# A change to a kernel

A Trainium2 kernel in raw Bass for eight cores. Each change is traced through the code before it is run; then its result is given, and at the end why.

## The inputs

From the reference program:

~~~python
D_MODEL = 1024
BATCH = 8
SEQ = 2048
DEPTH = 1
DEC_BATCH = 128
DEC_SEQ = 1
PAST_LEN = 16384
PAGE_SIZE = 128
POOL_WINDOWS = (2, 4, 8, 16)
N_POOL_GROUPS = len(POOL_WINDOWS)
POOL_WIDTH = D_MODEL // 2
POOL_GROUP = POOL_WIDTH // N_POOL_GROUPS
POOL_STATE = max(POOL_WINDOWS) - 1
GMLP_WIDTH = D_MODEL // 2
N_GMLP_GROUPS = 4
GMLP_GROUP = GMLP_WIDTH // N_GMLP_GROUPS
CHUNK = 128
D_FF = -(-8 * D_MODEL // (3 * 256)) * 256
IN_WIDTH = POOL_WIDTH + 2 * GMLP_WIDTH + 2 * D_MODEL
EPS = 1e-6
kernel_name = "pool_gmlp_gated_hybrid_step"
def setup_inputs(seed: int = 0) -> dict:
    key = jax.random.key(seed)
    ks = jax.random.split(key, 20)
    f32 = jnp.float32
    def nrm(k, shape, scale):
        return jax.random.normal(k, shape, f32) * scale
    def gain(k, shape):
        return 1.0 + 0.02 * jax.random.normal(k, shape, f32)
    return {
        "x_prompt": nrm(ks[0], (BATCH, SEQ, D_MODEL), 1.0),
        "x_sample": nrm(ks[1], (DEC_BATCH, DEC_SEQ, D_MODEL), 1.0),
        "state_pool": nrm(ks[2], (DEPTH, DEC_BATCH, POOL_STATE, POOL_WIDTH), 1.0),
        "w_in": nrm(ks[3], (DEPTH, D_MODEL, IN_WIDTH), D_MODEL ** -0.5),
        "g_mix": gain(ks[4], (DEPTH, D_MODEL)),
        "w_pool": nrm(ks[5], (DEPTH, N_POOL_GROUPS, POOL_GROUP, POOL_GROUP), POOL_GROUP ** -0.5),
        "s_pool": gain(ks[6], (DEPTH, POOL_WIDTH)),
        "w_s": nrm(ks[7], (DEPTH, N_GMLP_GROUPS, CHUNK, CHUNK), CHUNK ** -0.5),
        "b_s": gain(ks[8], (DEPTH, N_GMLP_GROUPS, CHUNK)),
        "g_v": gain(ks[9], (DEPTH, GMLP_WIDTH)),
        "w_pool_out": nrm(ks[10], (DEPTH, POOL_WIDTH, D_MODEL), POOL_WIDTH ** -0.5),
        "w_gmlp_out": nrm(ks[11], (DEPTH, GMLP_WIDTH, D_MODEL), GMLP_WIDTH ** -0.5),
        "w_out": nrm(ks[12], (DEPTH, D_MODEL, D_MODEL), D_MODEL ** -0.5),
        "g_ffn": gain(ks[13], (DEPTH, D_MODEL)),
        "w_gate": nrm(ks[14], (DEPTH, D_MODEL, D_FF), D_MODEL ** -0.5),
        "w_up": nrm(ks[15], (DEPTH, D_MODEL, D_FF), D_MODEL ** -0.5),
        "w_down": nrm(ks[16], (DEPTH, D_FF, D_MODEL), D_FF ** -0.5),
        "g_final": gain(ks[17], (D_MODEL,)),
    }
~~~

## The kernel

This version passes the check below. Parts that the changes do not touch are left out, as marked.

~~~python
import numpy as np
from contextlib import ExitStack
import concourse.bass as bass
import concourse.mybir as mybir
from concourse.bass_utils import run_bass_kernel_spmd
F32 = mybir.dt.float32
BF16 = mybir.dt.bfloat16
AF = mybir.ActivationFunctionType
ALU = mybir.AluOpType
D = 1024
DFF = 2816
NF = DFF // 128
SEQ = 2048
NSMP = 16
NCORES = 8
TPS = 1024
NSUP = SEQ // TPS
TW = TPS + NSMP
EPS = 1e-6
NSLOT = 4
SLOT_ELEMS = 4096
NBANK = 8
ENGS = ('sp', 'pool', 'act', 'dve', 'pe')
class Prog:
    def __init__(self):
        self.streams = {e: [] for e in ENGS}
        self.seq = {e: 0 for e in ENGS}
        self.waited = {e: {} for e in ENGS}
        self.lw = {}
        self.rd = {}
        self.dcnt = {}
    def _deps(self, eng, reads, writes):
        deps = []
        for r in reads:
            t = self.lw.get(r)
            if t is not None:
                deps.append(t)
        for w in writes:
            t = self.lw.get(w)
            if t is not None:
                deps.append(t)
            deps.extend(self.rd.get(w, ()))
        need = {}
        for (sk, val, peng) in deps:
            if peng == 'pe' and eng == 'pe':
                continue
            if self.waited[eng].get(sk, 0) >= val:
                continue
            if need.get(sk, 0) < val:
                need[sk] = val
        for sk, val in need.items():
            self.waited[eng][sk] = val
        return list(need.items())
    def _commit(self, tok, reads, writes):
        for r in reads:
            self.rd.setdefault(r, []).append(tok)
        for w in writes:
            self.lw[w] = tok
            self.rd[w] = []
    def op(self, eng, fn, reads=(), writes=()):
        waits = self._deps(eng, reads, writes)
        self.seq[eng] += 1
        sk = 'E_' + eng
        tok = (sk, self.seq[eng], eng)
        self._commit(tok, reads, writes)
        self.streams[eng].append((waits, fn, sk, 1))
        return tok
    def dma(self, q, fn, sk, reads=(), writes=()):
        waits = self._deps(q, reads, writes)
        self.dcnt[sk] = self.dcnt.get(sk, 0) + 16
        tok = (sk, self.dcnt[sk], None)
        self._commit(tok, reads, writes)
        self.streams[q].append((waits, fn, sk, 16))
        return tok
    def wait_all(self, eng, sks):
        waits = [(sk, self.dcnt[sk]) for sk in sks if self.dcnt.get(sk, 0) > 0]
        self.streams[eng].append((waits, None, None, 0))
    def sem_keys(self):
        keys = ['E_' + e for e in ('pool', 'act', 'dve', 'pe')]
        keys += sorted(self.dcnt.keys())
        return keys
    def run(self, eng, e, sems):
        for (waits, fn, sk, inc) in self.streams[eng]:
            for (wk, val) in waits:
                e.wait_ge(sems[wk], val)
            if fn is None:
                continue
            ins = fn(e)
            ins.then_inc(sems[sk], inc)
def build_nc():
    nc = bass.Bass("TRN2", target_bir_lowering=False)
    def din(name, shape):
        return nc.dram_tensor(name, list(shape), F32, kind="ExternalInput").ap()
    def dout(name, shape):
        return nc.dram_tensor(name, list(shape), F32, kind="ExternalOutput").ap()
    xp = din("xp", [SEQ, D])
    xs = din("xs", [NSMP, D])
    st = din("st", [NSMP * 15, 512])
    w_in = din("w_in", [D, 3584])
    g_mix = din("g_mix", [1, D])
    w_pool = din("w_pool", [4, 128, 128])
    s_pool = din("s_pool", [1, 512])
    w_s = din("w_s", [4, 128, 128])
    b_s = din("b_s", [1, 512])
    g_v = din("g_v", [1, 512])
    w_po = din("w_po", [512, D])
    w_go = din("w_go", [512, D])
    w_out = din("w_out", [D, D])
    g_ffn = din("g_ffn", [1, D])
    w_gate = din("w_gate", [D, DFF])
    w_up = din("w_up", [D, DFF])
    w_down = din("w_down", [DFF, D])
    g_fin = din("g_fin", [1, D])
    c_ident = din("c_ident", [128, 128])
    c_mask = din("c_mask", [128, 128])
    c_invcnt = din("c_invcnt", [128, 64])
    c_sel = din("c_sel", [120, 128])
    yp = dout("yp", [SEQ, D])
    ys = dout("ys", [NSMP, D])
    npp = dout("npp", [15, 512])
    nps = dout("nps", [NSMP, 15, 512])
    nvs = dout("nvs", [NSMP, 512])
    win_v = w_in.rearrange("(k p) m -> p k m", p=128)
    wpo_v = w_po.rearrange("(k p) m -> p k m", p=128)
    wgo_v = w_go.rearrange("(k p) m -> p k m", p=128)
    wout_v = w_out.rearrange("(k p) m -> p k m", p=128)
    wgate_v = w_gate.rearrange("(k p) m -> p k m", p=128)
    wup_v = w_up.rearrange("(k p) m -> p k m", p=128)
    wdown_v = w_down.rearrange("(f p) m -> p f m", p=128)
    st3 = st.rearrange("(b k) c -> b k c", k=15)
    es = ExitStack()
    with es:
        def sb(name, shape, dt):
            return es.enter_context(nc.sbuf_tensor(name, list(shape), dt))
        def ps(name, shape, dt):
            return es.enter_context(nc.psum_tensor(name, list(shape), dt))
        xbuf = sb("xbuf", [128, 9, D], F32)
        hT = sb("hT", [128, 8, TW], BF16)
        ovl = sb("ovl", [128, 25408], BF16)
        AB = sb("AB", [128, 2, 16 + TPS], F32)
        shr = sb("shr", [128, 2 * (16 + TPS)], F32)
# ... lines 142 to 146 left out
        AB_RES = [('ab', a_, k_) for a_ in range(2) for k_ in ('h', 0, 1, 2)]
        SHR_RES = ['t1', 't2'] + [('gab', a_, b_) for a_ in range(2) for b_ in range(2)]
        xstage_res = [AB_RES, AB_RES, SHR_RES, SHR_RES]
        ring = sb("ring", [128, NSLOT, SLOT_ELEMS], BF16)
        gmix_rep = sb("gmix_rep", [128, D], F32)
        gffn_rep = sb("gffn_rep", [128, D], F32)
        gfin_rep = sb("gfin_rep", [128, D], F32)
        gv_rep = sb("gv_rep", [128, 512], F32)
        ident_f = sb("ident_f", [128, 128], F32)
        ident_b = sb("ident_b", [128, 128], BF16)
        mask_f = sb("mask_f", [128, 128], F32)
        invcnt = sb("invcnt", [128, 4, 16], F32)
        sel = sb("sel", [120, 2, 4, 16], F32)
        stb = sb("stb", [120, 2, 512], F32)
        spT = sb("spT", [128, 4], F32)
        w00rep = sb("w00rep", [128, 4], F32)
        b0rep = sb("b0rep", [128, 4], F32)
        wpool_b = sb("wpool_b", [128, 4, 128], BF16)
        ws_nat = sb("ws_nat", [128, 4, 128], BF16)
        wsT = sb("wsT", [128, 4, 128], BF16)
        bs_rep = sb("bs_rep", [128, 4, 128], BF16)
        mhalf = sb("mhalf", [128, 1], F32)
        NCOL = 96
        ss = sb("ss", [128, NCOL], F32)
        ms = sb("ms", [128, NCOL], F32)
        rs = sb("rs", [128, NCOL], F32)
        halo = sb("halo", [128, 4, 16], F32)
        aTs = sb("aTs", [128, 4, 16], F32)
        stmp = sb("stmp", [128, 16], F32)
        tmp16 = sb("tmp16", [128, 16], F32)
        hb = sb("hb", [128, 2, D], BF16)
        junk = sb("junk", [128, 2, D], BF16)
        ftmp = sb("ftmp", [128, 2, 512], F32)
        gab = shr[:, 0:2048].rearrange("p (a b c) -> p a b c", a=2, b=2)
        vout = sb("vout", [16, 512], F32)
        nppbuf = sb("nppbuf", [16, 512], F32)
        npsbuf = sb("npsbuf", [16, 512], F32)
        o = 0
        pooled = ovl[:, o:o + 4 * TW].rearrange("p (g t) -> p g t", g=4); o += 4 * TW
        paT = ovl[:, o:o + 4 * TW].rearrange("p (g t) -> p g t", g=4); o += 4 * TW
        vtok = ovl[:, o:o + 9 * 512].rearrange("p (n c) -> p n c", n=9); o += 9 * 512
        sgT = ovl[:, o:o + 4 * TW].rearrange("p (g t) -> p g t", g=4); o += 4 * TW
        mergedT = ovl[:, o:o + 8 * TW].rearrange("p (g t) -> p g t", g=8); o += 8 * TW
        assert o <= 25408
        actT = ovl[:, 0:NF * TW].rearrange("p (f t) -> p f t", f=NF)
        PS = [ps("ps%d" % i, [128, 512], F32) for i in range(NBANK)]
        PSB = [p[:, :].bitcast(BF16).rearrange("p (k t) -> p k t", k=8) for p in PS]
        P = Prog()
        state = {'bank': 0, 'col': 0, 'hb': 0, 'ft': 0, 'ga': 0, 'cp': 0, 'jk': 0, 'yb': 0}
        held = set()
        def bank():
            while True:
                b = state['bank']
                state['bank'] = (b + 1) % NBANK
                if b not in held:
                    return b
        def newcol():
            c = state['col']
            state['col'] += 1
            assert c < NCOL
            return c
        def nxt(key, n):
            v = state[key]
            state[key] = (v + 1) % n
            return v
        def slot_view(slot, off, k, m):
            return ring[:, slot, off:off + k * m].rearrange("p (k m) -> p k m", k=k)
        blocks = []
        carry = {}
        for s in range(NSUP):
            for cb in (2, 0, 1):
                blocks.append([(0, 8, 512, win_v[:, :, cb * 512:(cb + 1) * 512])])
            for q in range(4):
                blocks.append([(0, 8, 256, win_v[:, :, 1536 + q * 256:1536 + (q + 1) * 256]),
                               (2048, 8, 256, win_v[:, :, 2560 + q * 256:2560 + (q + 1) * 256])])
                blocks.append([(0, 4, 256, wpo_v[:, :, q * 256:(q + 1) * 256]),
                               (1024, 4, 256, wgo_v[:, :, q * 256:(q + 1) * 256])])
            for half in range(2):
                blocks.append([(0, 8, 512, wout_v[:, :, half * 512:(half + 1) * 512])])
            for j in range(NF // 2):
                blocks.append([(0, 8, 256, wgate_v[:, :, j * 256:(j + 1) * 256]),
                               (2048, 8, 256, wup_v[:, :, j * 256:(j + 1) * 256])])
            for (f0, nf) in ((0, 6), (6, 8), (14, 8)):
                for half in range(2):
                    blocks.append([(0, nf, 512, wdown_v[:, f0:f0 + nf, half * 512:(half + 1) * 512])])
        rstate = {'issued': 0, 'next': 0}
        def ring_issue(j):
            slot = j % NSLOT
            for pi, (off, k, m, src) in enumerate(blocks[j]):
                dst = slot_view(slot, off, k, m)
                P.dma('pool',
                      (lambda e, dst=dst, src=src: e.dma_start(out=dst, in_=src)),
                      'w%d' % slot, reads=(), writes=[('ring', slot, pi)])
            fin = ('w%d' % slot, P.dcnt['w%d' % slot], None)
            for pi in range(len(blocks[j])):
                P.lw[('ring', slot, pi)] = fin
            rstate['issued'] = j + 1
        def ring_next():
            j = rstate['next']
            rstate['next'] += 1
            assert j < rstate['issued']
            slot = j % NSLOT
            return j, slot, [('ring', slot, 0), ('ring', slot, 1)]
        def ring_release(j):
            if j + NSLOT < len(blocks):
                assert rstate['issued'] == j + NSLOT
                ring_issue(j + NSLOT)
        cres = []
        def cdma(q, dst, src, res, noncontig=False, own=None):
            def fn(e, dst=dst, src=src):
                if noncontig:
                    with nc.allow_non_contiguous_dma(reason="tiny constant"):
                        return e.dma_start(out=dst, in_=src)
                return e.dma_start(out=dst, in_=src)
            if own is not None:
                P.dma(q, fn, own, reads=(), writes=[res])
                return
            sk = {'sp': 'cst', 'act': 'csta', 'pool': 'cstp'}[q]
            P.dma(q, fn, sk, reads=(), writes=[res])
            cres.append((sk, res))
        def xload(sidx, slot):
            R = 128 if slot < 8 else NSMP
            src = xp[sidx * TPS + slot * 128:sidx * TPS + (slot + 1) * 128, :] if slot < 8 else xs[:, :]
            P.dma('sp', (lambda e: e.dma_start(out=xbuf[:R, slot, :], in_=src)),
                  'x%d' % slot, reads=(), writes=[('x', slot, 0), ('x', slot, 1)])
        cdma('act', gmix_rep[:, :], g_mix[0:1, :].partition_broadcast(128), 'gmix', own='c_gmix')
        for slot in range(4):
            xload(0, slot)
        cdma('pool', ident_b[:, :], c_ident[:, :], 'ident_b', own='c_idb')
        for slot in range(4, 9):
            xload(0, slot)
        cdma('act', ident_f[:, :], c_ident[:, :], 'ident_f')
        cdma('act', mask_f[:, :], c_mask[:, :], 'mask_f')
        cdma('act', invcnt[:, :, :], c_invcnt.rearrange("p (g t) -> p g t", g=4), 'invcnt')
        cdma('act', sel[:, :, :, :], c_sel.rearrange("p (h g t) -> p h g t", h=2, g=4), 'sel')
        cdma('act', stb[:, 0, :], st[0:120, :], 'stb')
        cdma('act', stb[:, 1, :], st[120:240, :], 'stb1')
        cdma('sp', spT[:, :], s_pool.rearrange("o (g p) -> p (o g)", p=128), 'spT', True)
        cdma('sp', gv_rep[:, :], g_v[0:1, :].partition_broadcast(128), 'gv')
        cdma('sp', w00rep[:, :], w_s[:, 0, 0:1].rearrange("g o -> o g").partition_broadcast(128), 'w00', True)
        cdma('sp', b0rep[:, :], b_s.rearrange("o (g i) -> o g i", g=4)[:, :, 0].partition_broadcast(128), 'b0', True)
        def late_pool_consts():
            cdma('pool', wpool_b[:, :, :], w_pool.rearrange("g c d -> c g d"), 'wpool', own='c_wpool')
            cdma('pool', ws_nat[:, :, :], w_s.rearrange("g i j -> i g j"), 'ws_nat', own='c_wsnat')
            cdma('pool', bs_rep[:, :, :].rearrange("p g i -> p (g i)"), b_s[0:1, :].partition_broadcast(128),
                 'bs_rep', own='c_bsrep')
            for j in range(1, NSLOT):
                ring_issue(j)
        cdma('sp', gffn_rep[:, :], g_ffn[0:1, :].partition_broadcast(128), 'gffn')
        cdma('sp', gfin_rep[:, :], g_fin[0:1, :].partition_broadcast(128), 'gfin')
        for (sk, res) in cres:
            P.lw[res] = (sk, P.dcnt[sk], None)
        ring_issue(0)
        P.dma('sp', lambda e: e.dma_start(out=nps[:, 0:14, :], in_=st3[:, 1:15, :]), 'omisc')
        P.op('dve', lambda e: e.memset(ss[:, :], 0.0), writes=[('ss', c) for c in range(NCOL)])
        P.op('dve', lambda e: e.memset(mhalf[:, :], -0.5), writes=['mhalf'])
        def mm_group(out, lhs_fn, rhs_fn, n):
            def fn(e):
                ins = None
                for i in range(n):
                    ins = e.matmul(out=out, lhsT=lhs_fn(i), rhs=rhs_fn(i), start=(i == 0), stop=(i == n - 1))
                return ins
            return fn
        def rstd_stages(src_ap, R, width, src_res):
            k = newcol()
            def st_sq():
                ji = nxt('jk', 2)
                P.op('act', lambda e: e.activation(out=junk[:R, ji, 0:width], in_=src_ap, func=AF.Square,
                                                   accum_out=ss[:R, k:k + 1]),
                     reads=list(src_res), writes=[('ss', k), ('junk', ji)])
            def st_rs():
                P.op('dve', lambda e: e.tensor_scalar(out=ms[:R, k:k + 1], in0=ss[:R, k:k + 1],
                                                      scalar1=1.0 / width, scalar2=EPS,
                                                      op0=ALU.mult, op1=ALU.add),
                     reads=[('ss', k)], writes=[('ms', k)])
                P.op('pool', lambda e: e.tensor_tensor(out=rs[:R, k:k + 1], in0=ms[:R, k:k + 1],
                                                       in1=mhalf[:R, 0:1], op=ALU.pow),
                     reads=[('ms', k), 'mhalf'], writes=[('rs', k)])
            return k, st_sq, st_rs
        def rstd_chain(src_ap, R, width, src_res):
            k, a, b = rstd_stages(src_ap, R, width, src_res)
            a()
            b()
            return k
        def norm_stages(slot, R, col0, grep, gres, copy_eng=None, src=None, src_res=None):
            xres = [('x', slot, 0), ('x', slot, 1)] if src_res is None else list(src_res)
            xsrc = xbuf[:R, slot, :] if src is None else src
            k, st_sq, st_rs = rstd_stages(xsrc, R, D, xres)
            box = {}
            def st_h():
                hi = nxt('hb', 2)
                box['hi'] = hi
                P.op('dve', lambda e: e.scalar_tensor_tensor(out=hb[:R, hi, :], in0=xsrc,
                                                             scalar=rs[:R, k:k + 1], in1=grep[:R, :],
                                                             op0=ALU.mult, op1=ALU.mult),
                     reads=xres + [('rs', k), gres], writes=[('hb', hi)])
            def st_tr():
                hi = box['hi']
                b = bank()
                def trf(e):
                    ins = None
                    for kc in range(8):
                        ins = e.transpose(out=PSB[b][:, kc, :R], in_=hb[:R, hi, kc * 128:(kc + 1) * 128],
                                          identity=ident_b[:R, :R])
                    return ins
                P.op('pe', trf, reads=[('hb', hi), 'ident_b'], writes=[('ps', b)])
                src = PSB[b][:, :, :R]
                dst = hT[:, :, col0:col0 + R]
                ce = copy_eng if copy_eng is not None else 'act'
                if ce == 'act':
                    P.op('act', lambda e: e.activation(out=dst, in_=src, func=AF.Copy),
                         writes=[('hT', slot, 0), ('hT', slot, 1), ('ps', b)])
                else:
                    P.op('dve', lambda e: e.tensor_copy(out=dst, in_=src),
                         writes=[('hT', slot, 0), ('hT', slot, 1), ('ps', b)])
            return [st_sq, st_rs, st_h, st_tr]
        def pipeline(steps, lags):
            n = len(steps)
            for i in range(n + max(lags)):
                for si in range(len(lags)):
                    t = i - lags[si]
                    if 0 <= t < n:
                        steps[t][si]()
        def hT_res(tl):
            r = []
            for t in tl:
                r += [('hT', t, 0), ('hT', t, 1)]
            return r
        def ws_prep():
            wb_ = bank()
            def ws_tr(e):
                ins = None
                for g in range(4):
                    ins = e.transpose(out=PSB[wb_][:, g, :], in_=ws_nat[:, g, :], identity=ident_b[:, :])
                return ins
            P.op('pe', ws_tr, reads=['ws_nat', 'ident_b'], writes=[('ps', wb_)])
            for g in range(4):
                P.op('dve', lambda e, g=g: e.tensor_tensor(out=wsT[:, g, :], in0=PSB[wb_][:, g, :], in1=mask_f[:, :],
                                                           op=ALU.mult),
                     reads=['mask_f'], writes=[('wsT', g), ('ps', wb_)])
        for s in range(NSUP):
# ... lines 388 to 396 left out
            wv = slot_view(cslot, 0, 8, 512)
            def c_tile(slot, R, col0, wv=wv, cres_=cres_):
                b = bank()
                P.op('pe', mm_group(PS[b][:R, :],
                                    lambda i, col0=col0, R=R: hT[:, i, col0:col0 + R],
                                    lambda i, wv=wv: wv[:, i, :], 8),
                     reads=cres_ + hT_res([slot]), writes=[('ps', b)])
                fi = nxt('ft', 2)
                P.op('act', lambda e, b=b, fi=fi, R=R: e.activation(out=ftmp[:R, fi, :], in_=PS[b][:R, :],
                                                                   func=AF.Gelu_apprx_tanh),
                     reads=[], writes=[('ftmp', fi), ('ps', b)])
                k = rstd_chain(ftmp[:R, fi, :], R, 512, [('ftmp', fi)])
                if slot < 8:
                    P.op('dve', lambda e, fi=fi, R=R, k=k, slot=slot: e.scalar_tensor_tensor(
                        out=vtok[:R, slot, :], in0=ftmp[:R, fi, :], scalar=rs[:R, k:k + 1], in1=gv_rep[:R, :],
                        op0=ALU.mult, op1=ALU.mult),
                         reads=[('ftmp', fi), ('rs', k), 'gv'], writes=[('vtok', slot)])
                else:
                    P.op('dve', lambda e, fi=fi, R=R, k=k: e.scalar_tensor_tensor(
                        out=vout[:R, :], in0=ftmp[:R, fi, :], scalar=rs[:R, k:k + 1], in1=gv_rep[:R, :],
                        op0=ALU.mult, op1=ALU.mult),
                         reads=[('ftmp', fi), ('rs', k), 'gv'], writes=['vout'])
                    P.op('dve', lambda e, R=R, slot=slot: e.tensor_copy(out=vtok[:R, slot, :], in_=vout[:R, :]),
                         reads=['vout'], writes=[('vtok', slot)])
                    P.dma('sp', lambda e: e.dma_start(out=nvs[:, :], in_=vout[:NSMP, :]), 'omisc', reads=['vout'])
            if s == 0:
                pipeline([norm_stages(slot, R, col0, gmix_rep, 'gmix') for (slot, R, col0) in tts],
                         [0, 1, 2, 3])
                late_pool_consts()
            if s == 0:
                for (slot, R, col0) in tts:
                    c_tile(slot, R, col0)
                ws_prep()
            else:
                nsd = carry['nsd45']
                for c_ in (0, 1):
                    c_tile(*tts[c_])
                for t_ in (6, 7):
                    nsd[t_][3]()
                for (slot, R, col0) in tts[2:]:
                    c_tile(slot, R, col0)
            ring_release(cj)
            bj, bslot, bres = ring_next()
            wv = slot_view(bslot, 0, 8, 512)
            b4_list = []
            deferred_ops = []
            npp_pending = []
            for g in range(4):
# ... lines 445 to 449 left out
                else:
                    P.op('dve', lambda e, ai=ai, g=g: e.tensor_copy(out=AB[:, ai, 0:16], in_=halo[:, g, :]),
                         reads=[('halo', g)], writes=[('ab', ai, 'h')])
                for ci, (c0, W, tl) in enumerate(nts):
                    b = bank()
                    P.op('pe', mm_group(PS[b][:, :W],
                                        lambda i, g=g, wv=wv: wv[:, i, g * 128:(g + 1) * 128],
                                        lambda i, c0=c0, W=W: hT[:, i, c0:c0 + W], 8),
                         reads=bres + hT_res(tl), writes=[('ps', b)])
                    Wp = min(W, TPS - c0)
                    P.op('act', lambda e, b=b, ai=ai, c0=c0, W=Wp: e.activation(
                        out=AB[:, ai, 16 + c0:16 + c0 + W], in_=PS[b][:, :W], func=AF.Copy),
                         reads=[], writes=[('ab', ai, ci), ('ps', b)])
                    if Wp < W:
                        P.op('act', lambda e, b=b, g=g, Wp=Wp, W=W: e.activation(
                            out=aTs[:, g, :], in_=PS[b][:, Wp:W], func=AF.Copy),
                             reads=[], writes=[('aTs', g), ('ps', b)])
                while npp_pending:
                    npp_pending.pop(0)()
                def pool_chain(g=g, w=w, ai=ai, abres=abres, defer=False):
                    def OP(*a_, **k_):
                        if defer:
                            deferred_ops.append(lambda: P.op(*a_, **k_))
                        else:
                            P.op(*a_, **k_)
                    L = TPS
                    A = AB[:, ai, :]
                    OP('dve', lambda e, A=A: e.tensor_tensor(out=t1[:, 1:16 + L], in0=A[:, 1:16 + L],
                                                               in1=A[:, 0:15 + L], op=ALU.add),
                         reads=abres, writes=['t1'])
                    if g >= 1:
                        OP('dve', lambda e: e.tensor_tensor(out=t2[:, 3:16 + L], in0=t1[:, 3:16 + L],
                                                              in1=t1[:, 1:14 + L], op=ALU.add),
                             reads=['t1'], writes=['t2'])
                    if g >= 2:
# ... lines 485 to 508 left out
                        def npp_ops(A=A, g=g, abres=abres):
                            b = bank()
                            P.op('pe', lambda e: e.transpose(out=PS[b][:15, 0:128], in_=A[:, L + 1:L + 16],
                                                             identity=ident_f[:, :]),
                                 reads=abres + ['ident_f'], writes=[('ps', b)])
                            P.op('act', lambda e: e.activation(out=nppbuf[:15, g * 128:(g + 1) * 128],
                                                               in_=PS[b][:15, 0:128], func=AF.Copy),
                                 reads=[], writes=[('nppbuf', g), ('ps', b)])
# ... lines 517 to 553 left out
                def atr(e, b=b):
                    ins = None
                    for g in range(4):
                        ins = e.transpose(out=PS[b][:NSMP, g * 128:(g + 1) * 128], in_=aTs[:, g, :],
                                          identity=ident_f[:, :])
                    return ins
# ... lines 560 to 581 left out
                    def spat(e, bS=bS, g=g, ptl=ptl):
                        ins = None
                        for j, tslot in enumerate(ptl):
                            ins = e.matmul(out=PS[bS][:, j * 128:(j + 1) * 128],
                                           lhsT=vtok[:, tslot, g * 128:(g + 1) * 128], rhs=wsT[:, g, :],
                                           start=True, stop=True)
                        return ins
# ... lines 589 to 622 left out
            for q in range(4):
# ... lines 624 to 629 left out
                for dl in range(2):
                    d = 2 * q + dl
                    for (c0, W, tl) in nts:
# ... lines 633 to 648 left out
                        P.op('pe', mm_group(PS[bP][:, :W],
                                            lambda i, dl=dl, pow_=pow_: pow_[:, i, dl * 128:(dl + 1) * 128],
                                            lambda i, c0=c0, W=W: paT[:, i, c0:c0 + W], 4),
                             reads=fres + [('paT', gg, c0) for gg in range(4)], writes=[('ps', bP)])
                        P.op('dve', lambda e, bP=bP, gi=gi, W=W: e.tensor_tensor(
                            out=gab[:, gi, 0, :W], in0=gab[:, gi, 0, :W], in1=PS[bP][:, :W], op=ALU.mult),
                             reads=[('gab', gi, 0)], writes=[('gab', gi, 0), ('ps', bP)])
                        P.op('pe', mm_group(PS[bQ][:, :W],
                                            lambda i, dl=dl, gow=gow: gow[:, i, dl * 128:(dl + 1) * 128],
                                            lambda i, c0=c0, W=W: sgT[:, i, c0:c0 + W], 4),
                             reads=fres + [('sgT', gg, c0) for gg in range(4)], writes=[('ps', bQ)])
                        P.op('dve', lambda e, bQ=bQ, gi=gi, W=W: e.tensor_tensor(
                            out=gab[:, gi, 1, :W], in0=gab[:, gi, 1, :W], in1=PS[bQ][:, :W], op=ALU.mult),
                             reads=[('gab', gi, 1)], writes=[('gab', gi, 1), ('ps', bQ)])
                        P.op('dve', lambda e, gi=gi, d=d, c0=c0, W=W: e.tensor_tensor(
                            out=mergedT[:, d, c0:c0 + W], in0=gab[:, gi, 0, :W], in1=gab[:, gi, 1, :W], op=ALU.add),
                             reads=[('gab', gi, 0), ('gab', gi, 1)], writes=[('mergedT', d, c0)])
                ring_release(ej)
                ring_release(fj)
            def h_mm(gw, uw, hres, fl, c0, W, tl):
                bG = bank(); bU = bank()
                P.op('pe', mm_group(PS[bG][:, :W],
                                    lambda i: gw[:, i, fl * 128:(fl + 1) * 128],
                                    lambda i: hT[:, i, c0:c0 + W], 8),
                     reads=hres + hT_res(tl), writes=[('ps', bG)])
                P.op('pe', mm_group(PS[bU][:, :W],
                                    lambda i: uw[:, i, fl * 128:(fl + 1) * 128],
                                    lambda i: hT[:, i, c0:c0 + W], 8),
                     reads=hres + hT_res(tl), writes=[('ps', bU)])
                return bG, bU
            def h_evac(f, c0, W, bG, bU):
                fi = nxt('ft', 2)
                P.op('act', lambda e: e.activation(out=ftmp[:, fi, :W], in_=PS[bG][:, :W], func=AF.Silu),
                     reads=[], writes=[('ftmp', fi), ('ps', bG)])
                P.op('dve', lambda e: e.tensor_tensor(
                    out=actT[:, f, c0:c0 + W], in0=ftmp[:, fi, :W], in1=PS[bU][:, :W], op=ALU.mult),
                     reads=[('ftmp', fi)], writes=[('actT', f, c0), ('ps', bU)])
# ... lines 686 to 694 left out
            for (slot, R, col0) in tts:
                def st_mm(slot=slot, R=R, col0=col0):
                    c0n = chunk_of[slot]
                    for half in range(2):
# ... lines 699 to 707 left out
                ns = norm_stages(slot, R, col0, gffn_rep, 'gffn', copy_eng='act')
                def st0(st_mm=st_mm, sq=ns[0]):
                    st_mm()
                    sq()
# ... lines 712 to 744 left out
            for bk, (f0, nf) in enumerate(fgroups[:2]):
                for half in range(2):
# ... lines 747 to 755 left out
                    for (slot, R, col0) in tts:
                        def st_mm(slot=slot, R=R, col0=col0, wv=wv, ires=ires, half=half, f0=f0, nf=nf):
                            c0n = chunk_of[slot]
                            b = bank()
# ... lines 760 to 788 left out
            for (slot, R, col0) in (tts[4:] + tts[:4]):
                def st_mm(slot=slot, R=R, col0=col0, f0=f0, nf=nf, wvs_=wvs_, iress=iress):
                    c0n = chunk_of[slot]
                    for half in range(2):
# ... lines 793 to 804 left out
                def st0(st_mm=st_mm, st_sq=st_sq):
                    st_mm()
                    st_sq()
# ... lines 808 to 845 left out
            ring_release(ij1)
        P.wait_all('sp', ['o0', 'o1', 'o2', 'o3', 'o4', 'omisc'])
        sems = {}
        for key in P.sem_keys():
            sems[key] = es.enter_context(nc.semaphore(key))
        with nc.Block() as block:
            @block.sync
            def _(e):
                P.run('sp', e, sems)
            @block.gpsimd
            def _(e):
                P.run('pool', e, sems)
            @block.scalar
            def _(e):
                P.run('act', e, sems)
            @block.vector
            def _(e):
                P.run('dve', e, sems)
            @block.tensor
            def _(e):
                P.run('pe', e, sems)
    return nc
def _consts():
    ident = np.eye(128, dtype=np.float32)
    mask = np.triu(np.ones((128, 128), dtype=np.float32))
    invcnt = np.zeros((128, 4, 16), dtype=np.float32)
    sel = np.zeros((120, 2, 4, 16), dtype=np.float32)
    for g in range(4):
        w = 2 ** (g + 1)
        for t in range(16):
            invcnt[:, g, t] = 1.0 / min(w, t + 1)
        for bl in range(8):
            for k in range(15):
                if k >= 16 - w:
                    for h in range(2):
                        sel[bl * 15 + k, h, g, 8 * h + bl] = 1.0 / w
    return ident, mask, invcnt.reshape(128, 64), sel.reshape(120, 128)
_NC_CACHE = {}
def kernel(x_prompt, x_sample, state_pool, w_in, g_mix, w_pool, s_pool, w_s, b_s, g_v,
           w_pool_out, w_gmlp_out, w_out, g_ffn, w_gate, w_up, w_down, g_final):
    f = lambda a: np.ascontiguousarray(np.asarray(a, dtype=np.float32))
    if 'nc' not in _NC_CACHE:
        _NC_CACHE['nc'] = build_nc()
    nc = _NC_CACHE['nc']
    ident, mask, invcnt, sel = _consts()
    x_prompt = f(x_prompt); x_sample = f(x_sample); state_pool = f(state_pool)
    shared = {
        "w_in": f(w_in)[0], "g_mix": f(g_mix).reshape(1, D), "w_pool": f(w_pool)[0],
        "s_pool": f(s_pool).reshape(1, 512), "w_s": f(w_s)[0], "b_s": f(b_s).reshape(1, 512),
        "g_v": f(g_v).reshape(1, 512), "w_po": f(w_pool_out)[0], "w_go": f(w_gmlp_out)[0],
        "w_out": f(w_out)[0], "g_ffn": f(g_ffn).reshape(1, D), "w_gate": f(w_gate)[0],
        "w_up": f(w_up)[0], "w_down": f(w_down)[0], "g_fin": f(g_final).reshape(1, D),
        "c_ident": ident, "c_mask": mask, "c_invcnt": invcnt, "c_sel": sel,
    }
    in_maps = []
    for c in range(NCORES):
        m = dict(shared)
        m["xp"] = x_prompt[c]
        m["xs"] = np.ascontiguousarray(x_sample[c * NSMP:(c + 1) * NSMP, 0, :])
        m["st"] = np.ascontiguousarray(state_pool[0, c * NSMP:(c + 1) * NSMP].reshape(NSMP * 15, 512))
        in_maps.append(m)
    res = run_bass_kernel_spmd(nc, in_maps, core_ids=list(range(NCORES)))
    rr = res.results
    y_prompt = np.stack([rr[c]["yp"] for c in range(NCORES)], axis=0).astype(np.float32)
    y_sample = np.concatenate([rr[c]["ys"] for c in range(NCORES)], axis=0).reshape(128, 1, D).astype(np.float32)
    new_pool_prompt = np.stack([rr[c]["npp"] for c in range(NCORES)], axis=0)[None].astype(np.float32)
    new_pool_sample = np.concatenate([rr[c]["nps"] for c in range(NCORES)], axis=0)[None].astype(np.float32)
    new_v_sample = np.concatenate([rr[c]["nvs"] for c in range(NCORES)], axis=0).reshape(1, 128, 1, 512).astype(np.float32)
    return (y_prompt, y_sample, new_pool_prompt, new_pool_sample, new_v_sample)
~~~

## The check

Each version is built for the chip and then run in the instruction-level simulator with its race detector on. The run must end, and the outputs must be finite and agree with the reference within bounds. A version can fail by a data race, a semaphore race, a deadlock, NaN or inf, wrong values, a read of memory that it has not written, or a refusal by the build. The simulator fills memory that was never written with NaN and refuses most reads of bytes that still belong to an earlier tile.

## Change 1, to the kernel above

~~~diff
--- before.py
+++ after.py
@@ -21,6 +21,23 @@
 SLOT_ELEMS = 4096
 NBANK = 8
 ENGS = ('sp', 'pool', 'act', 'dve', 'pe')
+def _wblocks():
+    out = []
+    for cb in (2, 0, 1):
+        out.append([('w_in', 8, cb * 512, 512)])
+    for q in range(4):
+        out.append([('w_in', 8, 1536 + q * 256, 256), ('w_in', 8, 2560 + q * 256, 256)])
+        out.append([('w_po', 4, q * 256, 256), ('w_go', 4, q * 256, 256)])
+    for half in range(2):
+        out.append([('w_out', 8, half * 512, 512)])
+    for j in range(NF // 2):
+        out.append([('w_gate', 8, j * 256, 256), ('w_up', 8, j * 256, 256)])
+    for (f0, nf) in ((0, 6), (6, 8), (14, 8)):
+        for half in range(2):
+            out.append([('w_down%d' % f0, nf, half * 512, 512)])
+    return out
+WBLOCKS = _wblocks()
+WTOT = 128 * sum(k * m for blk in WBLOCKS for (_, k, _, m) in blk)
 class Prog:
     def __init__(self):
         self.streams = {e: [] for e in ENGS}
@@ -96,20 +113,14 @@
     xp = din("xp", [SEQ, D])
     xs = din("xs", [NSMP, D])
     st = din("st", [NSMP * 15, 512])
-    w_in = din("w_in", [D, 3584])
+    wpk = din("wpk", [1, WTOT])
     g_mix = din("g_mix", [1, D])
     w_pool = din("w_pool", [4, 128, 128])
     s_pool = din("s_pool", [1, 512])
     w_s = din("w_s", [4, 128, 128])
     b_s = din("b_s", [1, 512])
     g_v = din("g_v", [1, 512])
-    w_po = din("w_po", [512, D])
-    w_go = din("w_go", [512, D])
-    w_out = din("w_out", [D, D])
     g_ffn = din("g_ffn", [1, D])
-    w_gate = din("w_gate", [D, DFF])
-    w_up = din("w_up", [D, DFF])
-    w_down = din("w_down", [DFF, D])
     g_fin = din("g_fin", [1, D])
     c_ident = din("c_ident", [128, 128])
     c_mask = din("c_mask", [128, 128])
@@ -120,13 +131,6 @@
     npp = dout("npp", [15, 512])
     nps = dout("nps", [NSMP, 15, 512])
     nvs = dout("nvs", [NSMP, 512])
-    win_v = w_in.rearrange("(k p) m -> p k m", p=128)
-    wpo_v = w_po.rearrange("(k p) m -> p k m", p=128)
-    wgo_v = w_go.rearrange("(k p) m -> p k m", p=128)
-    wout_v = w_out.rearrange("(k p) m -> p k m", p=128)
-    wgate_v = w_gate.rearrange("(k p) m -> p k m", p=128)
-    wup_v = w_up.rearrange("(k p) m -> p k m", p=128)
-    wdown_v = w_down.rearrange("(f p) m -> p f m", p=128)
     st3 = st.rearrange("(b k) c -> b k c", k=15)
     es = ExitStack()
     with es:
@@ -188,6 +192,7 @@
         sgT = ovl[:, o:o + 4 * TW].rearrange("p (g t) -> p g t", g=4); o += 4 * TW
         mergedT = ovl[:, o:o + 8 * TW].rearrange("p (g t) -> p g t", g=8); o += 8 * TW
         assert o <= 25408
+        vg = ovl[:, 12 * TW + 9 * 512:12 * TW + 9 * 512 + 8 * 1024].bitcast(F32).rearrange("p (n c) -> p n c", n=8)
         actT = ovl[:, 0:NF * TW].rearrange("p (f t) -> p f t", f=NF)
         PS = [ps("ps%d" % i, [128, 512], F32) for i in range(NBANK)]
         PSB = [p[:, :].bitcast(BF16).rearrange("p (k t) -> p k t", k=8) for p in PS]
@@ -211,35 +216,23 @@
             return v
         def slot_view(slot, off, k, m):
             return ring[:, slot, off:off + k * m].rearrange("p (k m) -> p k m", k=k)
-        blocks = []
+        offs = []
+        o_ = 0
+        for blk in WBLOCKS:
+            e_ = sum(k * m for (_, k, _, m) in blk)
+            offs.append((o_, e_))
+            o_ += 128 * e_
+        blocks = offs * NSUP
         carry = {}
-        for s in range(NSUP):
-            for cb in (2, 0, 1):
-                blocks.append([(0, 8, 512, win_v[:, :, cb * 512:(cb + 1) * 512])])
-            for q in range(4):
-                blocks.append([(0, 8, 256, win_v[:, :, 1536 + q * 256:1536 + (q + 1) * 256]),
-                               (2048, 8, 256, win_v[:, :, 2560 + q * 256:2560 + (q + 1) * 256])])
-                blocks.append([(0, 4, 256, wpo_v[:, :, q * 256:(q + 1) * 256]),
-                               (1024, 4, 256, wgo_v[:, :, q * 256:(q + 1) * 256])])
-            for half in range(2):
-                blocks.append([(0, 8, 512, wout_v[:, :, half * 512:(half + 1) * 512])])
-            for j in range(NF // 2):
-                blocks.append([(0, 8, 256, wgate_v[:, :, j * 256:(j + 1) * 256]),
-                               (2048, 8, 256, wup_v[:, :, j * 256:(j + 1) * 256])])
-            for (f0, nf) in ((0, 6), (6, 8), (14, 8)):
-                for half in range(2):
-                    blocks.append([(0, nf, 512, wdown_v[:, f0:f0 + nf, half * 512:(half + 1) * 512])])
         rstate = {'issued': 0, 'next': 0}
         def ring_issue(j):
             slot = j % NSLOT
-            for pi, (off, k, m, src) in enumerate(blocks[j]):
-                dst = slot_view(slot, off, k, m)
-                P.dma('pool',
-                      (lambda e, dst=dst, src=src: e.dma_start(out=dst, in_=src)),
-                      'w%d' % slot, reads=(), writes=[('ring', slot, pi)])
-            fin = ('w%d' % slot, P.dcnt['w%d' % slot], None)
-            for pi in range(len(blocks[j])):
-                P.lw[('ring', slot, pi)] = fin
+            off, ne = blocks[j]
+            dst = ring[:, slot, 0:ne]
+            src = wpk[0:1, off:off + 128 * ne].rearrange("o (p e) -> (o p) e", p=128)
+            P.dma('pool',
+                  (lambda e, dst=dst, src=src: e.dma_start(out=dst, in_=src)),
+                  'w%d' % slot, reads=(), writes=[('ring', slot, 0), ('ring', slot, 1)])
             rstate['issued'] = j + 1
         def ring_next():
             j = rstate['next']
@@ -270,36 +263,35 @@
             P.dma('sp', (lambda e: e.dma_start(out=xbuf[:R, slot, :], in_=src)),
                   'x%d' % slot, reads=(), writes=[('x', slot, 0), ('x', slot, 1)])
         cdma('act', gmix_rep[:, :], g_mix[0:1, :].partition_broadcast(128), 'gmix', own='c_gmix')
-        for slot in range(4):
+        for slot in range(9):
             xload(0, slot)
         cdma('pool', ident_b[:, :], c_ident[:, :], 'ident_b', own='c_idb')
-        for slot in range(4, 9):
-            xload(0, slot)
-        cdma('act', ident_f[:, :], c_ident[:, :], 'ident_f')
-        cdma('act', mask_f[:, :], c_mask[:, :], 'mask_f')
-        cdma('act', invcnt[:, :, :], c_invcnt.rearrange("p (g t) -> p g t", g=4), 'invcnt')
-        cdma('act', sel[:, :, :, :], c_sel.rearrange("p (h g t) -> p h g t", h=2, g=4), 'sel')
-        cdma('act', stb[:, 0, :], st[0:120, :], 'stb')
-        cdma('act', stb[:, 1, :], st[120:240, :], 'stb1')
-        cdma('sp', spT[:, :], s_pool.rearrange("o (g p) -> p (o g)", p=128), 'spT', True)
-        cdma('sp', gv_rep[:, :], g_v[0:1, :].partition_broadcast(128), 'gv')
-        cdma('sp', w00rep[:, :], w_s[:, 0, 0:1].rearrange("g o -> o g").partition_broadcast(128), 'w00', True)
-        cdma('sp', b0rep[:, :], b_s.rearrange("o (g i) -> o g i", g=4)[:, :, 0].partition_broadcast(128), 'b0', True)
+        ring_issue(0)
         def late_pool_consts():
+            cdma('pool', ws_nat[:, :, :], w_s.rearrange("g i j -> i g j"), 'ws_nat', own='c_wsnat')
+            ring_issue(1)
             cdma('pool', wpool_b[:, :, :], w_pool.rearrange("g c d -> c g d"), 'wpool', own='c_wpool')
-            cdma('pool', ws_nat[:, :, :], w_s.rearrange("g i j -> i g j"), 'ws_nat', own='c_wsnat')
             cdma('pool', bs_rep[:, :, :].rearrange("p g i -> p (g i)"), b_s[0:1, :].partition_broadcast(128),
                  'bs_rep', own='c_bsrep')
-            for j in range(1, NSLOT):
+            for j in range(2, NSLOT):
                 ring_issue(j)
-        cdma('sp', gffn_rep[:, :], g_ffn[0:1, :].partition_broadcast(128), 'gffn')
-        cdma('sp', gfin_rep[:, :], g_fin[0:1, :].partition_broadcast(128), 'gfin')
-        for (sk, res) in cres:
-            P.lw[res] = (sk, P.dcnt[sk], None)
-        ring_issue(0)
+        cdma('sp', gv_rep[:, :], g_v[0:1, :].partition_broadcast(128), 'gv', own='c_gv')
+        cdma('sp', mask_f[:, :], c_mask[:, :], 'mask_f', own='c_mask')
+        cdma('sp', invcnt[:, :, :], c_invcnt.rearrange("p (g t) -> p g t", g=4), 'invcnt', own='c_inv')
+        cdma('sp', sel[:, :, :, :], c_sel.rearrange("p (h g t) -> p h g t", h=2, g=4), 'sel', own='c_sel')
+        cdma('sp', stb[:, 0, :], st[0:120, :], 'stb', own='c_stb0')
+        cdma('sp', stb[:, 1, :], st[120:240, :], 'stb1', own='c_stb1')
+        cdma('sp', ident_f[:, :], c_ident[:, :], 'ident_f', own='c_idf')
+        cdma('sp', spT[:, :], s_pool.rearrange("o (g p) -> p (o g)", p=128), 'spT', True, own='c_sp')
+        cdma('sp', w00rep[:, :], w_s[:, 0, 0:1].rearrange("g o -> o g").partition_broadcast(128), 'w00', True, own='c_w00')
+        cdma('sp', b0rep[:, :], b_s.rearrange("o (g i) -> o g i", g=4)[:, :, 0].partition_broadcast(128), 'b0', True, own='c_b0')
+        cdma('sp', gffn_rep[:, :], g_ffn[0:1, :].partition_broadcast(128), 'gffn', own='c_gffn')
+        cdma('sp', gfin_rep[:, :], g_fin[0:1, :].partition_broadcast(128), 'gfin', own='c_gfin')
         P.dma('sp', lambda e: e.dma_start(out=nps[:, 0:14, :], in_=st3[:, 1:15, :]), 'omisc')
+        P.op('dve', lambda e: e.memset(mhalf[:, :], -0.5), writes=['mhalf'])
+        P.op('act', lambda e: e.activation(out=tmp16[:, 0:1], in_=mhalf[:, 0:1], func=AF.Gelu_apprx_tanh),
+             reads=['mhalf'], writes=['tmp16'])
         P.op('dve', lambda e: e.memset(ss[:, :], 0.0), writes=[('ss', c) for c in range(NCOL)])
-        P.op('dve', lambda e: e.memset(mhalf[:, :], -0.5), writes=['mhalf'])
         def mm_group(out, lhs_fn, rhs_fn, n):
             def fn(e):
                 ins = None
@@ -419,14 +411,68 @@
                     P.op('dve', lambda e, R=R, slot=slot: e.tensor_copy(out=vtok[:R, slot, :], in_=vout[:R, :]),
                          reads=['vout'], writes=[('vtok', slot)])
                     P.dma('sp', lambda e: e.dma_start(out=nvs[:, :], in_=vout[:NSMP, :]), 'omisc', reads=['vout'])
+            v_sq, v_rest = [], []
             if s == 0:
-                pipeline([norm_stages(slot, R, col0, gmix_rep, 'gmix') for (slot, R, col0) in tts],
-                         [0, 1, 2, 3])
-                late_pool_consts()
-            if s == 0:
-                for (slot, R, col0) in tts:
-                    c_tile(slot, R, col0)
-                ws_prep()
+                kv = [newcol() for _ in range(9)]
+                def v_src(slot, R):
+                    return (vg[:, slot, :], ('vg', slot)) if slot < 8 else (ftmp[:R, 0, :], ('ftmp', 0))
+                def head_stages(slot, R, col0):
+                    ns = norm_stages(slot, R, col0, gmix_rep, 'gmix', copy_eng=('dve' if slot % 2 else 'act'))
+                    vs, vres = v_src(slot, R)
+                    def st_c():
+                        b = bank()
+                        P.op('pe', mm_group(PS[b][:R, :], lambda i: hT[:, i, col0:col0 + R],
+                                            lambda i: wv[:, i, :], 8),
+                             reads=cres_ + hT_res([slot]), writes=[('ps', b)])
+                        P.op('act', lambda e: e.activation(out=vs, in_=PS[b][:R, :], func=AF.Gelu_apprx_tanh),
+                             reads=[], writes=[vres, ('ps', b)])
+                    def sq():
+                        ji = nxt('jk', 2)
+                        P.op('act', lambda e: e.activation(out=junk[:R, ji, 0:512], in_=vs, func=AF.Square,
+                                                           accum_out=ss[:R, kv[slot]:kv[slot] + 1]),
+                             reads=[vres], writes=[('ss', kv[slot]), ('junk', ji)])
+                    v_sq.append(sq)
+                    return ns + [st_c]
+                def v_tail(lo, hi):
+                    ka, kb = kv[lo], kv[hi - 1] + 1
+                    P.op('dve', lambda e: e.tensor_scalar(out=ms[:, ka:kb], in0=ss[:, ka:kb], scalar1=1.0 / 512,
+                                                          scalar2=EPS, op0=ALU.mult, op1=ALU.add),
+                         reads=[('ss', k_) for k_ in range(ka, kb)], writes=[('ms', k_) for k_ in range(ka, kb)])
+                    P.op('pool', lambda e: e.tensor_tensor(out=rs[:, ka:kb], in0=ms[:, ka:kb],
+                                                           in1=mhalf[:, 0:1].to_broadcast([128, kb - ka]), op=ALU.pow),
+                         reads=[('ms', k_) for k_ in range(ka, kb)] + ['mhalf'],
+                         writes=[('rs', k_) for k_ in range(ka, kb)])
+                    for slot in range(lo, hi):
+                        k = kv[slot]
+                        if slot < 8:
+                            P.op('pool', lambda e, slot=slot, k=k: e.tensor_scalar(
+                                out=vg[:, slot, :], in0=vg[:, slot, :], scalar1=rs[:, k:k + 1], scalar2=None,
+                                op0=ALU.mult),
+                                 reads=[('vg', slot), ('rs', k)], writes=[('vg', slot)])
+                            P.op('pool', lambda e, slot=slot: e.tensor_tensor(
+                                out=vtok[:, slot, :], in0=vg[:, slot, :], in1=gv_rep[:, :], op=ALU.mult),
+                                 reads=[('vg', slot), 'gv'], writes=[('vtok', slot)])
+                        else:
+                            P.op('pool', lambda e, k=k: e.tensor_scalar(
+                                out=vout[:, :], in0=ftmp[:NSMP, 0, :], scalar1=rs[:NSMP, k:k + 1], scalar2=None,
+                                op0=ALU.mult),
+                                 reads=[('ftmp', 0), ('rs', k)], writes=['vout'])
+                            P.op('pool', lambda e: e.tensor_tensor(
+                                out=vout[:, :], in0=vout[:, :], in1=gv_rep[:NSMP, :], op=ALU.mult),
+                                 reads=['vout', 'gv'], writes=['vout'])
+                            P.op('pool', lambda e: e.tensor_copy(out=vtok[:NSMP, 8, :], in_=vout[:, :]),
+                                 reads=['vout'], writes=[('vtok', 8)])
+                            P.dma('sp', lambda e: e.dma_start(out=nvs[:, :], in_=vout[:, :]), 'omisc', reads=['vout'])
+                hsteps = [head_stages(slot, R, col0) for (slot, R, col0) in tts]
+                lags = [0, 0, 1, 2, 3]
+                for i_ in range(len(hsteps) + 3):
+                    for si_ in (0, 1, 2, 4, 3):
+                        t_ = i_ - lags[si_]
+                        if 0 <= t_ < len(hsteps):
+                            hsteps[t_][si_]()
+                    if i_ == 2:
+                        late_pool_consts()
+                v_rest = [(3, lambda: v_tail(0, 4)), (8, lambda: v_tail(4, 9)), (9, ws_prep)]
             else:
                 nsd = carry['nsd45']
                 for c_ in (0, 1):
@@ -464,6 +510,12 @@
                         P.op('act', lambda e, b=b, g=g, Wp=Wp, W=W: e.activation(
                             out=aTs[:, g, :], in_=PS[b][:, Wp:W], func=AF.Copy),
                              reads=[], writes=[('aTs', g), ('ps', b)])
+                    it_ = g * len(nts) + ci
+                    if it_ < len(v_sq):
+                        v_sq[it_]()
+                    for (at_, fn_) in v_rest:
+                        if at_ == it_:
+                            fn_()
                 while npp_pending:
                     npp_pending.pop(0)()
                 def pool_chain(g=g, w=w, ai=ai, abres=abres, defer=False):
@@ -662,7 +714,8 @@
                              reads=[('gab', gi, 1)], writes=[('gab', gi, 1), ('ps', bQ)])
                         P.op('dve', lambda e, gi=gi, d=d, c0=c0, W=W: e.tensor_tensor(
                             out=mergedT[:, d, c0:c0 + W], in0=gab[:, gi, 0, :W], in1=gab[:, gi, 1, :W], op=ALU.add),
-                             reads=[('gab', gi, 0), ('gab', gi, 1)], writes=[('mergedT', d, c0)])
+                             reads=[('gab', gi, 0), ('gab', gi, 1)],
+                             writes=[('mergedT', d, c0)] + ([('vg', t_) for t_ in range(8)] if s == 0 else []))
                 ring_release(ej)
                 ring_release(fj)
             def h_mm(gw, uw, hres, fl, c0, W, tl):
@@ -889,12 +942,18 @@
     nc = _NC_CACHE['nc']
     ident, mask, invcnt, sel = _consts()
     x_prompt = f(x_prompt); x_sample = f(x_sample); state_pool = f(state_pool)
+    wd = f(w_down)[0]
+    mats = {"w_in": f(w_in)[0], "w_po": f(w_pool_out)[0], "w_go": f(w_gmlp_out)[0], "w_out": f(w_out)[0],
+            "w_gate": f(w_gate)[0], "w_up": f(w_up)[0],
+            "w_down0": wd[0:768], "w_down6": wd[768:1792], "w_down14": wd[1792:2816]}
+    packed = np.concatenate([
+        np.concatenate([mats[n][:, c:c + m].reshape(k, 128, m).transpose(1, 0, 2).reshape(128, k * m)
+                        for (n, k, c, m) in blk], axis=1).reshape(-1)
+        for blk in WBLOCKS]).reshape(1, WTOT)
     shared = {
-        "w_in": f(w_in)[0], "g_mix": f(g_mix).reshape(1, D), "w_pool": f(w_pool)[0],
+        "wpk": packed, "g_mix": f(g_mix).reshape(1, D), "w_pool": f(w_pool)[0],
         "s_pool": f(s_pool).reshape(1, 512), "w_s": f(w_s)[0], "b_s": f(b_s).reshape(1, 512),
-        "g_v": f(g_v).reshape(1, 512), "w_po": f(w_pool_out)[0], "w_go": f(w_gmlp_out)[0],
-        "w_out": f(w_out)[0], "g_ffn": f(g_ffn).reshape(1, D), "w_gate": f(w_gate)[0],
-        "w_up": f(w_up)[0], "w_down": f(w_down)[0], "g_fin": f(g_final).reshape(1, D),
+        "g_v": f(g_v).reshape(1, 512), "g_ffn": f(g_ffn).reshape(1, D), "g_fin": f(g_final).reshape(1, D),
         "c_ident": ident, "c_mask": mask, "c_invcnt": invcnt, "c_sel": sel,
     }
     in_maps = []
~~~

### Trace

1. The diff, in order.
 - `_wblocks`/`WBLOCKS`/`WTOT`: host layout of 30 weight blocks per superblock.
 - Inputs: seven weight tensors become `wpk [1, WTOT]`; their views go.
 - `vg`: an F32 view in `ovl`.
 - `blocks = offs * NSUP`; `ring_issue` becomes one DMA per block on `w0`..`w3`.
 - Constants: all nine `xload` calls first, `ring_issue(0)` earlier, each constant on its own semaphore; late pool constants reordered.
 - A Gelu into `tmp16[:, 0:1]`; the memsets of `ss` and `mhalf` swapped.
 - For `s == 0`: `head_stages`, `v_tail` and a hand-made pipeline replace `pipeline` and `c_tile`.
 - g loop: hooks at `it_`; `mergedT` writes also claim `('vg', t_)`.
 - Host: `packed` replaces the seven matrices.

2. Packing. Block 0 is `('w_in', 8, 1024, 512)`, so 4096 elements per partition. The host takes `[1024, 512]`, reshapes it to `(8,128,512)` and transposes to `(128,8,512)`, so row p holds k-major runs of 512. `src` splits `128*4096` with `p=128`, the same order. A gate block concatenates two `[128, 2048]` parts on axis 1, matching offsets 0 and 2048. The po/go block has `4*256 + 4*256 = 2048`, parts at 0 and 1024. The largest block is 4096, equal to `SLOT_ELEMS`. The f0=0 down block takes `wd[0:768]`, k=6. Packing agrees with the old slot layout.

3. Ring counts. `ring_issue(0)` raises `w0` to 16. Blocks 1, 2, 3 are issued by `late_pool_consts` at `i_ == 2`, so `issued` is 4 when `ring_release(cj)` asserts `rstate['issued'] == j + NSLOT` with j=0. Both names `('ring', slot, 0)` and `('ring', slot, 1)` now receive the one DMA's token, so the hand-made `fin` is no longer needed. The last trip, block 59, goes to slot 3.

4. Constants. Every `cdma` on `sp` has `own=`, so its resource token is the full 16 of a private semaphore. `cres` is empty and its removed fix-up loop has nothing left to fix. `mhalf` is written by the DVE before the ACT Gelu, which lists it in `reads`. The `ss` memset registers all 96 columns before any `accum_out`.

5. Does `vg` fit and stay clear of its neighbours? `12*1040 + 4608 = 17088` is where `mergedT` begins; `vg` takes 8192 of `mergedT`'s 8320 elements, ending at 25280. The byte offset 34176 is a multiple of 4. The first `mergedT` write in `s == 0` lists all eight `vg` names as writes, so `_deps` takes the tokens of their Pool readers. That overlap closes.

6. `v_tail`. `kv` takes nine consecutive columns before any `norm_stages` call, so `ka:kb` is contiguous. With `len(nts)` equal to 3, as the `('ab', a, 0..2)` names suggest, `it_` runs 0 to 11. Squares 0..3 are emitted by `it_ = 3`, and square 8 precedes `v_tail(4, 9)` at 8. Column `kv[8]` gets only 16 rows of accumulator, but the memset of `ss` wrote the other rows. Pool operands are `ms`, `mhalf`, `rs`, `vg`, `gv_rep`, `vtok`, `vout`, `ftmp`, all SBUF; the Trainium skill's PSUM page bars GpSimd only from PSUM. In `_deps` only PE-on-PE dependencies are skipped, so consecutive Pool ops wait on `E_pool`. Whether hidden lines take `ftmp` between the head and trip 8 is not shown.

7. Pipeline order. At `i_ = 2`: sq/rs of tile 2, h of tile 1, tr of tile 0. At `i_ = 3`: h of tile 2, `st_c` of tile 0, then tr of tile 1. At `i_ = 11`: `st_c` of tile 8. `hb` alternates and tile t's transpose is emitted after h of t+1, in the other buffer. Each `st_c` lists `hT_res([slot])` and follows its transpose copy. Emission order is sound.

8. Which weights does `st_c` read? It passes `lambda i: wv[:, i, :]`. In the earlier `c_tile`, the signature was `wv=wv` and the lambda was `lambda i, wv=wv:`. Question: when is `wv` looked up? `mm_group` returns `fn(e)`, and only that `fn` calls `rhs_fn(i)`. `P.op` merely appends `fn` to `streams`; `Prog.run` calls `fn(e)` inside `nc.Block()`, after both trips of `for s in range(NSUP)`. `head_stages` does not bind `wv` as a parameter or local, so the name is `build_nc`'s own variable. By contrast `R`, `col0`, `slot`, `b` and `vs` are per-call locals and are right.

9. Is `wv` rebound before `run`? Yes: `wv = slot_view(bslot, 0, 8, 512)` follows in the same loop body, and `s = 1` rebinds it again. The down loop later uses `wv=wv` as a default with `half` and `f0`, so it most likely rebinds it too, though lines 747 to 755 are left out. Blocks per superblock are 3+8+2+11+6 = 30. From printed assignments alone the final value is block 31, slot 3; if the down loop assigns it, its last block is 30+24+3 = 57, slot 1. If the hidden last pair also assigned it, block 59 gives slot 3. None of these is slot 0, and each has k=8, m=512, so shapes fit and the build does not object.

10. Dependencies are computed at `P.op` time from `cres_`, which is `('ring', 0, 0)` and `('ring', 0, 1)`: PE waits for `w0 >= 16` and nothing on `w1` or `w3`. The emitted matmuls of all nine tiles therefore read slot 1 (or 3) while the Pool queue's DMA for block 1 (or 3), issued at `i_ == 2` just before tile 0's `st_c`, writes it. The reader tokens are also filed under slot 0, so nothing orders these reads with that write in either direction.

11. Could another wait order it by accident? `st_c` also waits for its PSUM bank and the hT copy. The hT copy depends on DVE, ACT, PE and Pool's `pow`; none is a completion of the weight DMA. The Pool `pow` of tile 3 and later sits after the DMA instruction on the queue, but the Trainium skill's DMA page says only the full 16 on the completion semaphore shows that data has landed. The first PE wait on `w1` comes with the g loop, after all nine `st_c`. So the accesses are unordered.

12. What shows first? Block 1 moves 128*4096*4 = 2 MiB from DRAM, about 5 µs at the skill's 436 GB/s, so tile 0's matmul may also read unwritten bytes, giving NaN. Were the data landed, the v part would be computed from the weights of `cb = 0` or another block: wrong values. The unordered pair exists on every schedule, while NaN depends on timing.

13. Forecast: the packing, `vg` and `v_tail` close. The late-bound `wv` in `st_c` does not. The first fault expected is a data race between PE reads of a ring slot and the Pool-queue DMA filling it; NaN from unfilled slots comes next, wrong `vtok` and `nvs` after that.

Verdict before the run: it fails with a data race (chance of passing: 3 in 100).

### Result

The version read memory that it had not written, or went out of bounds.

~~~text
RuntimeError: Attempt to read data for sbuf tensor ring (id: 12) accessed memory that's uninitialized
~~~

## Trying a fix

Steps 8 to 12 found it: `st_c` looks up `wv` only when `Prog.run` calls the group, so PE reads another slot of `ring` (id: 12) while its wait covers `w0`. "Uninitialized" is step 12's unfilled slot. Binding `wv` when `st_c` emits the group restores slot 0.

~~~diff
--- before.py
+++ after.py
@@ -423,5 +423,5 @@
                         b = bank()
                         P.op('pe', mm_group(PS[b][:R, :], lambda i: hT[:, i, col0:col0 + R],
-                                            lambda i: wv[:, i, :], 8),
+                                            lambda i, wv=wv: wv[:, i, :], 8),
                              reads=cres_ + hT_res([slot]), writes=[('ps', b)])
                         P.op('act', lambda e: e.activation(out=vs, in_=PS[b][:R, :], func=AF.Gelu_apprx_tanh),
~~~

All nine `st_c` calls happen before `wv = slot_view(bslot, 0, 8, 512)`, so the default takes the slot 0 view that `cres_` guards. Other late names, such as `kv`, keep their value. No count or space changes. Faults still hidden could be a left-out reader of `stb1` that relied on the old shared semaphore, or a left-out writer of `ftmp` before trip 8. Both look unlikely, so a pass is expected. Chance of passing: 88 in 100.

The patched version passed the check.

The run confirms that binding `wv` in `st_c` removes the failure, and no second fault shows in the check; the patched version was not run on a chip. The patch cures the fault: the matmuls again read the slot their wait covers. It adds no wait and gives up no part of the change. The two risks in the forecast, over `stb1` and `ftmp`, were guesses at left-out lines, and the pass bears neither out.

## Why change 1 failed

The rule comes from the code: a Python closure looks up a free name when it is called, while `P.op` fixes the waits at once from `cres_`. A stored lambda can therefore read one slot under the wait of another. Before the change, `wv=wv` on `c_tile` and on its lambda kept the two together.

A chip would be harmed (not run). The code settles it: even landed data would be the wrong weights.

The trace in hindsight. Steps 8 to 11 reached the cause; the forecast in step 13 named the wrong symptom. Step 12 wrote "tile 0's matmul may also read unwritten bytes, giving NaN", and step 13 then put the race first. The check lists a read of unwritten memory as a failure of its own, and the simulator refused that read.

Step 12 rightly made NaN depend on timing, but it did not weigh how likely it was. Which slot is read last rests on left-out lines, as step 9 says. Slots 1 to 3 have no earlier writer in the program, and block 1 is issued only after the `ws_nat` DMA, one stage before tile 0's `st_c`. On a chip its 2 MiB takes about 5.9 µs at the roughly 358 GB/s that the Trainium skill's SBUF page gives for HBM transfers, plus about 2 µs fixed. The 436 GB/s used is that page's SBUF-side limit. With no wait on the DMA, PE could reach tile 0's `st_c` before Pool had issued block 1, and then an unwritten read is the first report.

To carry over. When an instruction builder is stored and called later, check that each name it uses that is reassigned before the call is bound when its waits are computed, as `wv=wv` does. A late-bound view of a slot with no earlier writer and no wait can be reported as an uninitialized read instead of a race.
